# A change to a kernel

A Trainium2 kernel in raw Bass. Each change is traced through the code before it is run; then its result is given, and at the end why.

## The inputs

From the reference program:

~~~python
D_MODEL = 2048
BATCH = 1
SEQ = 256
DEPTH = 1
GRID_W = 64
CTX_LEN = 256
NA_HEADS = 8
NA_HEAD_DIM = 128
NA_WIDTH = NA_HEADS * NA_HEAD_DIM
NA_WIN_ROWS = 8
NA_WIN_COLS = 16
DIFF_HEADS = 8
DIFF_HEAD_DIM = 64
DIFF_V_DIM = 2 * DIFF_HEAD_DIM
DIFF_QK_WIDTH = DIFF_HEADS * 2 * DIFF_HEAD_DIM
DIFF_V_WIDTH = DIFF_HEADS * DIFF_V_DIM
N_QKV = 3 * NA_WIDTH + 2 * DIFF_QK_WIDTH + DIFF_V_WIDTH
N_GATE = 2 * D_MODEL
D_FF = 5632
CONV_WIDTH = 3
Q_BLOCK = 128
ROPE_BASE = 10000.0
EPS = 1e-6
kernel_name = "hybrid_natten_diffattn_convffn_dit_block"
_drawn_inputs = setup_inputs
def setup_inputs(seed: int = 0) -> dict:
    key = jax.random.key(seed)
    ks = jax.random.split(key, 24)
    f = jnp.float32
    nrm = lambda k, shp, s: jax.random.normal(k, shp, f) * s
    return {
        "x": nrm(ks[0], (BATCH, SEQ, D_MODEL), 1.0),
        "c": nrm(ks[1], (BATCH, D_MODEL), 1.0),
        "ctx": nrm(ks[2], (BATCH, CTX_LEN, D_MODEL), 1.0),
        "c_ctx": nrm(ks[3], (D_MODEL,), 1.0),
        "ada_w": nrm(ks[4], (DEPTH, D_MODEL, 6 * D_MODEL), 0.5 * D_MODEL ** -0.5),
        "ada_b": nrm(ks[5], (DEPTH, 6 * D_MODEL), 0.02),
        "norm1_g": 1.0 + nrm(ks[6], (DEPTH, D_MODEL), 0.05),
        "w_in": nrm(ks[7], (DEPTH, D_MODEL, N_QKV + N_GATE), D_MODEL ** -0.5),
        "na_rpb": nrm(ks[8], (DEPTH, NA_HEADS, 2 * NA_WIN_ROWS - 1, 2 * NA_WIN_COLS - 1), 0.1),
        "diff_lambda": nrm(ks[9], (DEPTH, 4, DIFF_HEAD_DIM), 0.1),
        "diff_norm_g": 1.0 + nrm(ks[10], (DEPTH, DIFF_V_DIM), 0.05),
        "w_branch_a": nrm(ks[11], (DEPTH, NA_WIDTH, D_MODEL), NA_WIDTH ** -0.5),
        "w_branch_b": nrm(ks[12], (DEPTH, DIFF_V_WIDTH, D_MODEL), DIFF_V_WIDTH ** -0.5),
        "w_out": nrm(ks[13], (DEPTH, D_MODEL, D_MODEL), D_MODEL ** -0.5),
        "norm2_g": 1.0 + nrm(ks[14], (DEPTH, D_MODEL), 0.05),
        "ffn_w_up": nrm(ks[15], (DEPTH, D_MODEL, 2 * D_FF), D_MODEL ** -0.5),
        "ffn_conv_w": nrm(ks[16], (DEPTH, CONV_WIDTH, 2 * D_FF), CONV_WIDTH ** -0.5),
        "ffn_conv_b": nrm(ks[17], (DEPTH, 2 * D_FF), 0.02),
        "ffn_w_down": nrm(ks[18], (DEPTH, D_FF, D_MODEL), D_FF ** -0.5),
        "final_norm_g": 1.0 + nrm(ks[19], (D_MODEL,), 0.05),
    }
def setup_inputs(seed=0):
    import zlib
    import numpy as np
    out = dict(_drawn_inputs(seed))
    spreads = {}
    factors = {'norm1_g': 8.0,
     'na_rpb': 8.0,
     'diff_lambda': 8.0,
     'diff_norm_g': 7.314,
     'norm2_g': 3.541,
     'ffn_conv_b': 8.0}
    for name, (base, spread) in spreads.items():
        noise = np.random.default_rng([zlib.crc32(name.encode()), seed]).standard_normal(out[name].shape)
        drawn = base * np.exp(spread * noise) if base else spread * noise
        out[name] = __import__('jax').numpy.asarray(drawn.astype(out[name].dtype))
    for name, factor in factors.items():
        out[name] = (out[name] * factor).astype(out[name].dtype)
    return out
~~~

## The kernel

This version passes the check below. Parts that the changes do not touch are left out, as marked.

~~~python
import math
from contextlib import ExitStack
import numpy as np
import concourse.bass as bass
from concourse import mybir
F32 = mybir.dt.float32
F32R = mybir.dt.float32r
ACT = mybir.ActivationFunctionType
ALU = mybir.AluOpType
AX = mybir.AxisListType
P = 128
D = 2048
SEQ = 256
GRID_W = 64
# ... lines 15 to 25 left out
MAP_DIM = 64
D_FF = 5632
TAPS = 3
EPS = 1e-6
# ... lines 30 to 33 left out
KC = D // P
TOK = SEQ // P
UNIT = 1024
GROUP = 512
TILES = GROUP // P
SLOTS = 8
SPLIT_SLOTS = 4
ADA_SLOTS = 4
FF_TILES = D_FF // P
FF_GROUPS = D_FF // GROUP
# ... lines 44 to 54 stand in the diff
QUARTERS = 4
SHARE = KC // QUARTERS
def head_units():
    units = [("ada", 0, kc) for kc in range(KC)]
    for q in range(1, QUARTERS):
        units += [("ada", q, kc) for kc in range(KC // 2)] + [("k", 2 * q - 2)]
        units += [("ada", q, kc) for kc in range(KC // 2, KC)] + [("k", 2 * q - 1)]
# ... lines 62 to 72 stand in the diff
C_IDENT, C_ROT, C_COS, C_SIN, C_MASK = 0, 128, 256, 512, 768
C_ALL = 832
V_C, V_CC, V_ADAB, V_N1, V_N2, V_CONV, V_CONVB, V_DNG = 0, 16, 32, 128, 144, 160, 424, 512
V_ALL = 513
def shape_constants():
# ... lines 78 to 93 left out
    col = np.arange(P) % GRID_W
# ... lines 95 to 98 left out
def block_program(nc, x, c, ctx, c_ctx, ada_w, ada_b, norm1_g, w_in, na_rpb, diff_lambda, diff_norm_g,
# ... lines 100 to 103 left out
    def place(name, at, shape, dtype=F32):
        return nc.alloc_sbuf_tensor_at(name, shape, dtype, offset=base + at)
    raw = place("raw", 0, [P, SLOTS, UNIT])
    w_hi = place("w_hi", 32 * kb, [P, SPLIT_SLOTS, UNIT], F32R)
    w_lo = place("w_lo", 48 * kb, [P, SPLIT_SLOTS, UNIT], F32R)
# ... lines 109 to 123 left out
    tokens = place("tokens", arena, [P, 2 * TOK, D])
# ... lines 125 to 132 left out
    g1_rows = place("g1_rows", arena + 32 * kb, [P, D])
    y = place("y", arena + 40 * kb, [P, TOK, GROUP])
    x2_normed = place("x2_normed", arena, [P, TOK, D])
    modulated2 = place("modulated2", arena + 16 * kb, [P, 4, 2, SEQ])
    hidden = place("hidden", arena, [P, FF_TILES, SEQ])
    att = 172 * kb
    aT = place("aT", att, [P, HEADS, SEQ])
# ... lines 140 to 146 stand in the diff
    scores = place("scores", tmp, [P, 3, 2 * SEQ])
    na_pT = place("na_pT", tmp + 6 * kb, [P, 2 * TOK, P])
    diff_e = place("diff_e", tmp, [P, 2, 2, 2 * SEQ])
    diff_sq = place("diff_sq", tmp, [P, HEADS * TOK, HD])
    bT = place("bT", tmp, [P, HEADS, SEQ])
    sig_a = place("sig_a", tmp, [P, TOK, GROUP])
    sig_b = place("sig_b", tmp + 4 * kb, [P, TOK, GROUP])
    f_hi = place("f_hi", tmp, [P, SPLIT_SLOTS, SEQ], F32R)
    f_lo = place("f_lo", tmp + 4 * kb, [P, SPLIT_SLOTS, SEQ], F32R)
    squares_out = place("squares_out", lat, [P, UNIT])
    final_tmp = place("final_tmp", con + 16 * kb, [P, TOK, D])
    at = 200 * kb
    def keep(name, shape, dtype=F32):
        nonlocal at
        t = place(name, at, shape, dtype)
        at += (4 * int(np.prod(shape[1:])) + 31) // 32 * 32
# ... lines 163 to 172 stand in the diff
    gain2 = keep("gain2", [P, KC])
    ones = keep("ones", [P, 1])
    rms1 = keep("rms1", [P, 2 * TOK])
    row_max = keep("row_max", [P, 3, 2])
    row_sum = keep("row_sum", [P, 3, 2])
    lam = keep("lam", [P, 2])
    warm = keep("warm", [P, 1])
    rms_o = keep("rms_o", [P, HEADS * TOK])
    dng = keep("dng", [P, 1])
    ssq2 = keep("ssq2", [P, TOK, 4])
# ... lines 183 to 190 left out
    ident = consts[:, C_IDENT:C_IDENT + P]
    rpb_pad = nc.dram_tensor("rpb_pad", [HEADS * RPB_ROWS, PAD_ROW], F32)
    ps = nc.alloc_psum_tensor("ps", [P, 8, GROUP], F32)
    with ExitStack() as es:
        def sem(name):
            return es.enter_context(nc.semaphore(name))
        def sems(name, n):
            return [sem(f"{name}{i}") for i in range(n)]
        raw_landed = sems("raw_landed", SLOTS)
        hi_ready = sems("hi_ready", SLOTS)
        lo_ready = sems("lo_ready", SLOTS)
        used = sems("used", SLOTS)
# ... lines 203 to 205 left out
        rows2_landed = sem("rows2_landed")
        tokens_landed = sem("tokens_landed")
        ctx_landed = sem("ctx_landed")
        vecs_turned = sem("vecs_turned")
        vecs_ready = sem("vecs_ready")
# ... lines 211 to 213 left out
        c_ready = sem("c_ready")
        lam_landed = sem("lam_landed")
        lam_step = sem("lam_step")
        lam_exp = sem("lam_exp")
        lam_ready = sem("lam_ready")
        squares1 = sem("squares1")
        rms1_step = sem("rms1_step")
# ... lines 221 to 233 stand in the diff
        mod_ready = sem("mod_ready")
        half_read = sem("half_read")
        kv_read = sem("kv_read")
        q_read = sem("q_read")
# ... lines 238 to 321 left out
        w_in_v = w_in[0].rearrange("(k p) n -> p k n", p=P)
# ... lines 323 to 341 left out
        def is_first(j):
            return isinstance(j, int) and j == 0
        @block.sync
        def _(sp):
            def load(j, s, src, parts=2):
                if not is_first(j):
                    sp.wait_ge(lo_ready[s], j)
                dst = raw[:, s, :].rearrange("p (a n) -> p a n", a=parts)
                sp.dma_start(dst, src).then_inc(raw_landed[s], 16)
# ... lines 351 to 371 stand in the diff
                cols = [g * GROUP + (col - GROUP) for col in (GATE_A, GATE_B, 0)]
                for n in range(2):
                    for s in range(SLOTS):
                        load(jobs[n], s, w_in_v[:, 2 * s:2 * s + 2, bass.ds(cols[n], GROUP)])
                col = cols[2]
                for s in range(SLOTS):
                    src = (pa_v, pb_v)[s // 4]
                    load(jobs[2], s, src[:, 2 * (s % 4):2 * (s % 4) + 2, bass.ds(col, GROUP)])
            with sp.Fori(1, D // GROUP + 1) as g:
                job, col = sp.snap(g + (JOB_OUT - 1)), g * GROUP - GROUP
# ... lines 382 to 389 left out
            with sp.Fori(1, FF_GROUPS) as g:
                job = sp.snap(g + (JOB_DOWN - 1))
                rows = [TILES * g + (t - TILES) for t in range(TILES)]
# ... lines 393 to 395 left out
            for s in range(SLOTS):
                row, half = FF_TILES - TILES + s % TILES, s // TILES
                load(JOB_DOWN + FF_GROUPS - 1, s, down_v[:, row:row + 1, UNIT * half:UNIT * (half + 1)], parts=1)
            for t, half, ready, count in ((0, 0, out_ready, 1), (0, 1, out_ready, 2), (1, 0, out1_ready, 1),
                                          (1, 1, out_ready, 3)):
                at = slice(half * UNIT, (half + 1) * UNIT)
                sp.wait_ge(ready, count)
                sp.dma_start(out[0, t * P:(t + 1) * P, at], final_tmp[:, t, at]).then_inc(out_stored, 16)
            sp.wait_ge(out_stored, 16 * 2 * TOK)
        @block.gpsimd
        def _(pool):
# ... lines 407 to 423 left out
            pool.wait_ge(mod1_ready, QUARTERS)
# ... lines 425 to 447 left out
            pool.dma_start(x2[:], x[0].rearrange("(t p) n -> p t n", p=P)).then_inc(x2_landed, 16)
            pool.wait_ge(used[7], JOB_OUT)
            pool.dma_start(final_rows[:], final_norm_g.rearrange("(a n) -> a n", a=1).to_broadcast([P, D]))\
                .then_inc(final_landed, 16)
# ... lines 452 to 458 stand in the diff
                    act.wait_ge(used[s + SPLIT_SLOTS], j)
                act.copy(w_hi[:, s % SPLIT_SLOTS, :], raw[:, s, :]).then_inc(hi_ready[s], 1)
            def warm_up(func):
                act.activation(warm[:], ones[:], func)
            def by_row(vector):
                return vector.rearrange("a (k p) -> (a k) p", p=P)
            act.dma_start(param_rows[0:96, 1, :], by_row(ada_b)).then_inc(rows2_landed, 16)
            act.dma_start(param_rows[96:96 + KC, 1, :], by_row(norm1_g)).then_inc(rows2_landed, 16)
            act.dma_start(param_rows[96 + KC:P, 1, :], by_row(norm2_g)).then_inc(rows2_landed, 16)
            for tap in range(TAPS):
                act.dma_start(param_rows[0:2 * FF_TILES, 2 + tap, :], by_row(ffn_conv_w[0, tap:tap + 1, :]))\
                    .then_inc(rows2_landed, 16)
            act.dma_start(param_rows[0:2 * FF_TILES, 5, :], by_row(ffn_conv_b)).then_inc(rows2_landed, 16)
            act.dma_start(param_rows[2 * FF_TILES:2 * FF_TILES + 1, 5, :], diff_norm_g).then_inc(rows2_landed, 16)
            act.wait_ge(ones_ready, 1)
# ... lines 474 to 482 stand in the diff
                act.activation(junk[:], tokens[:, t, :], ACT.Square, accum_out=rms1[:, t:t + 1]).then_inc(squares1, 1)
            def root1(st):
                act.wait_ge(rms1_step, 3 * st + 1)
                part = rms1[:, st * TOK:(st + 1) * TOK]
# ... lines 487 to 497 stand in the diff
                if kc >= 4:
                    act.wait_ge(hT_ready, kc - 3)
                for st in range(2):
                    act.activation(modulated[:, kc % 4, st, :], ps[:, turn_bank(kc), st * SEQ:(st + 1) * SEQ],
                                   ACT.Identity, bias=shift1[:, st, kc:kc + 1],
                                   scale=gain1[:, st, kc:kc + 1]).then_inc(modulated_ready, 1)
            def read_result(j):
                kind, col = PROJECTIONS[j - JOB_NA]
                g = (col // GROUP) % 2
                b = 4 * (j % 2)
                act.wait_ge(used[7], j + 1)
                if kind == "k":
                    act.copy(kT[:, TILES * g:TILES * (g + 1), :], ps[:, b:b + 4, :]).then_inc(kv_read, 1)
                elif kind == "v":
                    act.copy(v_sb[:, :, g * GROUP:(g + 1) * GROUP], ps[:, b:b + 4, :])\
# ... lines 513 to 557 stand in the diff
                        round_hi(j, s)
                    if s == 3:
                        read_result(j - 1)
            for s in range(SPLIT_SLOTS - 1):
                round_hi(JOB_DIFF, s)
# ... lines 563 to 579 left out
            for n in range(N):
# ... lines 581 to 587 left out
                act.copy(na_pT[:], ps[:, 6 + n % 2, :].rearrange("p (a b) -> p a b", a=4)).then_inc(na_pT_ready, 1)
            for j in range(JOB_DIFF, JOB_MERGE):
                for s in range(SLOTS):
# ... lines 591 to 594 left out
                    if s == 4 and j == JOB_MERGE - 1:
                        act.wait_ge(na_out, HEADS * TOK)
                        act.copy(aT_hi[:], aT[:]).then_inc(aT_hi_ready, 1)
# ... lines 598 to 611 left out
            for n in range(N):
# ... lines 613 to 619 left out
                if n >= 1:
                    act.wait_ge(df_summed, n)
                    act.copy(diff_o[:, n - 1, :], ps[:, 6 + (n - 1) % 2, 0:P]).then_inc(df_out, 1)
            act.wait_ge(df_summed, N)
            act.copy(diff_o[:, N - 1, :], ps[:, 6 + (N - 1) % 2, 0:P]).then_inc(df_out, 1)
# ... lines 625 to 627 left out
            act.activation(rms_o[:], rms_o[:], ACT.Sqrt).then_inc(o_step, 1)
# ... lines 629 to 636 left out
            act.copy(bT_hi[:], bT[:]).then_inc(bT_hi_ready, 1)
# ... lines 638 to 641 left out
            def merge_group(g, first):
# ... lines 643 to 647 left out
                for s in range(SLOTS):
                    if not first or s >= 2:
                        round_hi(j + 1, s)
                    if s == 3:
                        act.wait_ge(used[7], j + 1)
# ... lines 653 to 707 left out
            def conv_begin(n, b):
                act.wait_ge(used[7], n + JOB_UP + 1)
                if not is_first(n):
                    act.wait_ge(conv_done, n)
                act.copy(conv_in[:], ps[:, b:b + 4, 0:SEQ]).then_inc(up_half_read, 1)
            def conv_middle(n, tile, dst):
                act.wait_ge(up_read, n + 1)
                for t in range(TILES):
                    act.activation(dst[:, t, :], conv_in[:, t, :], ACT.Identity,
                                   bias=vecs[:, bass.ds(tile + (V_CONVB + t), 1)],
                                   scale=vecs[:, bass.ds(tile + (V_CONV + 88 + t), 1)]).then_inc(conv_mid, 1)
# ... lines 719 to 746 left out
            def f_high(i, t, first):
                if not first:
                    act.wait_ge(used[2 * t + 1], i + JOB_DOWN)
# ... lines 750 to 767 left out
            for half in range(2):
                for t in range(TOK):
                    if half or t:
                        act.wait_ge(squares3, TOK * half + t)
                    act.wait_ge(x3_ready, TOK * half + t + 1)
                    act.activation(squares_out[:], x2[:, t, half * UNIT:(half + 1) * UNIT], ACT.Square,
                                   accum_out=ssq3[:, t, half:half + 1]).then_inc(squares3, 1)
                    if half == 1:
                        act.wait_ge(rms3_step, 4 * t + 2)
                        act.activation(rms3[:, t:t + 1], rms3[:, t:t + 1], ACT.Sqrt).then_inc(rms3_step, 1)
            act.wait_ge(rms3_step, 8)
            act.wait_ge(x3_weighted, TOK)
            part = final_tmp[:, 1, 0:UNIT]
            act.mul(part, part, rms3[:, 1:2]).then_inc(out1_ready, 1)
        @block.vector
        def _(dve):
            def split_lo(j, s):
                dve.wait_ge(hi_ready[s], j + 1)
                dve.tensor_tensor(w_lo[:, s % SPLIT_SLOTS, :], raw[:, s, :], w_hi[:, s % SPLIT_SLOTS, :],
                                  ALU.subtract).then_inc(lo_ready[s], 1)
            steps = 0
            def step(ins):
                nonlocal steps
                steps += 1
# ... lines 792 to 798 stand in the diff
            dve.wait_ge(exp_c_ready, 1)
# ... lines 800 to 826 stand in the diff
            def split_modulated(kc):
                dve.wait_ge(modulated_ready, 2 * kc + 2)
                dve.tensor_copy(hT[:, :, 0, kc, :], modulated[:, kc % 4, :, :]).then_inc(hT_hi_ready, 1)
                dve.wait_ge(hT_hi_ready, kc + 1)
                dve.tensor_tensor(hT[:, :, 1, kc, :], modulated[:, kc % 4, :, :], hT[:, :, 0, kc, :],
                                  ALU.subtract).then_inc(hT_ready, 1)
            def ada_step(g, kc):
                slot, turns = kc // 2 % ADA_SLOTS, KC // 2 // ADA_SLOTS
                dve.wait_ge(ada_landed[slot], 16 * (turns * g + kc // 2 // ADA_SLOTS + 1))
                raw_columns = ada_raw[:, slot, kc % 2, :]
# ... lines 837 to 842 left out
                else:
                    dve.wait_ge(ada_summed, KC * g + kc)
                    dve.scalar_tensor_tensor(acc, raw_columns, silu_c[:, kc:kc + 1], acc,
                                             ALU.mult, ALU.add).then_inc(ada_summed, 1)
            def read_mod(j):
                groups = ada_groups(j - 1)
                if groups:
                    first, n = 4 * groups[0], 4 * len(groups)
                    dve.wait_ge(mod_summed, groups[-1] + 1)
                    dve.tensor_tensor(mod[:, first:first + n], ps[:, ada_bank(j), 0:n],
                                      vecs[:, V_ADAB + 2 * KC + first:V_ADAB + 2 * KC + first + n],
                                      ALU.add).then_inc(mod_ready, len(groups))
            def read_result(j):
                kind, col = PROJECTIONS[j - JOB_NA]
                if kind != "q":
                    return
                g = (col // GROUP) % 2
                b = 4 * (j % 2)
                q = qT[:, TILES * g:TILES * (g + 1), :]
                dve.wait_ge(half_read, g + 1 + (2 if j >= JOB_DIFF else 0))
                dve.tensor_tensor(q, q, ps[:, b:b + 4, SEQ:2 * SEQ], ALU.add).then_inc(q_read, 1)
            def ada_steps(j, s):
                steps = [(g, kc) for g in ada_groups(j) for kc in range(KC)]
# ... lines 866 to 871 stand in the diff
                                         lam_in[:, (2 * m + 1) * MAP_DIM:(2 * m + 2) * MAP_DIM], 1.0, 0.0,
                                         ALU.mult, ALU.add, lam[:, m:m + 1]).then_inc(lam_step, 1)
# ... lines 874 to 930 stand in the diff
                        read_mod(j)
                    if j > JOB_NA + 1 or s >= 2:
                        split_lo(j, s)
# ... lines 934 to 936 left out
            for s in range(SPLIT_SLOTS - 1):
                split_lo(JOB_DIFF, s)
# ... lines 939 to 968 left out
            for n in range(N):
                dve.wait_ge(na_exp, n + 1)
                dve.reciprocal(row_sum[:, n % 3, 0:1], row_sum[:, n % 3, 0:1]).then_inc(na_recip, 1)
# ... lines 972 to 981 left out
            def rope(n):
# ... lines 983 to 987 left out
                dve.tensor_tensor(rope_tmp[:, n % 2, :, :], ps[:, b, :].rearrange("p (a q) -> p a q", a=2), sin,
                                  ALU.mult).then_inc(rope_sin, 1)
                dve.tensor_tensor(x, x, cos, ALU.mult).then_inc(rope_cos, 1)
                dve.wait_ge(rope_sin, n + 1)
                dve.wait_ge(rope_cos, n + 1)
                dve.tensor_tensor(x, x, rope_tmp[:, n % 2, :, :], ALU.add).then_inc(roped, 1)
            for j in range(JOB_DIFF, JOB_MERGE):
                for s in range(SLOTS):
# ... lines 996 to 1004 left out
                    if j == JOB_MERGE - 1:
                        if s == 7:
                            dve.wait_ge(aT_hi_ready, 1)
                            dve.tensor_tensor(aT_lo[:], aT[:], aT_hi[:], ALU.subtract).then_inc(aT_ready, 1)
# ... lines 1009 to 1023 left out
            for n in range(N):
                dve.wait_ge(df_exp, 2 * n + 2)
                dve.reciprocal(row_sum[:, n % 3, :], row_sum[:, n % 3, :]).then_inc(df_recip, 1)
# ... lines 1027 to 1151 left out
            def conv_sides(n, tile, dst):
# ... lines 1153 to 1158 left out
                for t in range(TILES):
                    ins = dve.scalar_tensor_tensor(dst[:, t, 0:SEQ - 1], conv_in[:, t, 1:SEQ],
# ... lines 1161 to 1191 left out
            def down_job(i, first, last=False):
                for s in range(SLOTS):
                    split_lo(i + JOB_DOWN, s)
                    t = s if last else s // 2
                    if (last and s < TILES) or (not last and s % 2 == 0):
                        dve.wait_ge(f_hi_ready, TILES * i + t + 1)
                        dve.tensor_tensor(f_lo[:, t:t + 1, :], hidden[:, bass.ds(TILES * i + t, 1), :],
                                          f_hi[:, t:t + 1, :], ALU.subtract).then_inc(f_lo_ready, 1)
                    if first:
                        up_steps(FF_GROUPS - 1, s)
            def add_down(half):
                at = slice(half * UNIT, (half + 1) * UNIT)
                for t in range(TOK):
                    if half:
                        if t == 0:
                            dve.wait_ge(down_tile, 1)
                        else:
                            dve.wait_ge(used[7], JOB_DOWN + FF_GROUPS)
                    b = 4 * half + 2 * t
                    dve.tensor_tensor(final_tmp[:, t, at], ps[:, b:b + 2, :].rearrange("p a n -> p (a n)"),
                                      g2_rows[:, at], ALU.mult).then_inc(out3_gated, 1)
                    dve.wait_ge(out3_gated, 2 * half + t + 1)
                    dve.tensor_tensor(x2[:, t, at], x2[:, t, at], final_tmp[:, t, at], ALU.add)\
                        .then_inc(x3_ready, 1)
            def weigh(half, t):
                at = slice(half * UNIT, (half + 1) * UNIT)
                dve.wait_ge(x3_ready, TOK * half + t + 1)
# ... lines 1219 to 1225 left out
            dve.wait_ge(used[3], JOB_DOWN + FF_GROUPS)
# ... lines 1227 to 1231 left out
            for t in range(TOK):
                factor = rms3[:, t:t + 1]
                dve.wait_ge(squares3, TOK + t + 1)
                dve.tensor_reduce(factor, ssq3[:, t, :], AX.X, ALU.add).then_inc(rms3_step, 1)
                dve.wait_ge(rms3_step, 4 * t + 1)
                dve.tensor_scalar(factor, factor, 1.0 / D, EPS, ALU.mult, ALU.add).then_inc(rms3_step, 1)
                weigh(1, t)
                dve.wait_ge(rms3_step, 4 * t + 3)
                dve.reciprocal(factor, factor).then_inc(rms3_step, 1)
                dve.wait_ge(rms3_step, 4 * t + 4)
                dve.wait_ge(x3_weighted, TOK + t + 1)
                for half in ((0, 1), (1,))[t]:
                    part = final_tmp[:, t, half * UNIT:(half + 1) * UNIT]
                    dve.tensor_scalar(part, part, factor, None, ALU.mult).then_inc(out_ready, 1)
        @block.tensor
        def _(pe):
            def take(j, s):
                pe.wait_ge(lo_ready[s], j + 1)
            def row4(s):
                return s % SPLIT_SLOTS
            pe.wait_ge(ident_landed, 16)
# ... lines 1253 to 1267 stand in the diff
                    pe.wait_ge(normed1, 2 * TOK)
                if kc >= 2:
                    pe.wait_ge(modulated_ready, 2 * (kc - 1))
                if kc % SHARE == 1:
                    pe.wait_ge(mod1_ready, kc // SHARE + 1)
                for t in range(2 * TOK):
                    mm = pe.transpose(ps[:, turn_bank(kc), t * P:(t + 1) * P], tokens[:, t, kc * P:(kc + 1) * P],
                                      ident)
                mm.then_inc(tokens_turned, 1)
            def turn_mod(q):
                pe.wait_ge(mod_rows_ready, q + 1)
# ... lines 1279 to 1296 stand in the diff
                pe.matmul(o, w_hi[:, row4(slot), at], hT[:, :, 0, kc, :], start=(kc == 0), stop=False)
                pe.matmul(o, w_hi[:, row4(slot), at], hT[:, :, 1, kc, :], start=False, stop=False)
                return pe.matmul(o, w_lo[:, row4(slot), at], hT[:, :, 0, kc, :], start=False, stop=(kc == KC - 1))
            def unit_k(s, slot, t, b):
                for i in range(2):
                    mm = products_k(slot, t, b, 2 * s + i, i)
# ... lines 1303 to 1319 stand in the diff
                                turn_tokens(KC - 3)
# ... lines 1321 to 1337 stand in the diff
                            turn_mod(q)
                        if since == 4:
                            turn_tokens(kc + 1)
                        if since == 7:
                            turn_tokens(kc + 2)
                    elif q < QUARTERS - 1:
                        if since == 1:
                            turn_tokens(kc + 1)
                        if since == 5:
# ... lines 1347 to 1349 left out
            def sum_mod(g, j):
                b, col = ada_bank(j), TILES * ada_groups(j - 1).index(g)
# ... lines 1352 to 1388 left out
            def df_scores(n):
# ... lines 1390 to 1393 left out
                for m in range(2):
                    half = slice(m * MAP_DIM, (m + 1) * MAP_DIM)
                    pe.matmul(ps[:, 2 * (n % 2) + m, :], qT[half, h, t * P:(t + 1) * P], kT[half, h, :],
                              start=True, stop=True).then_inc(df_scored, 1)
            def projection(j):
                kind, _ = PROJECTIONS[j - JOB_NA]
# ... lines 1400 to 1407 left out
                for s in range(SLOTS):
# ... lines 1409 to 1423 left out
                    mm.then_inc(used[s], 1)
# ... lines 1425 to 1505 left out
            def part(t):
                return lambda kc, n: t[:, kc, n * P:(n + 1) * P]
            def spread(n, col, b):
                for kc in range(KC):
                    mm = pe.matmul(ps[:, b + kc // 4, (kc % 4) * P:(kc % 4 + 1) * P],
                                   mod[:, col + kc:col + kc + 1].to_broadcast([P, P]), ident,
                                   start=True, stop=True)
                mm.then_inc(n, 1)
# ... lines 1514 to 1595 left out
            def both(kc):
                return h2T[:, kc, :, :]
# ... lines 1598 to 1618 left out
            def down_job(i, first, last):
                for s in range(SLOTS):
                    take(i + JOB_DOWN, s)
                    half, t = divmod(s, TILES) if last else (s % 2, s // 2)
# ... lines 1623 to 1660 left out
~~~

## The check

Each version is built for the chip and then run in the instruction-level simulator with its race detector on. The run must end, and the outputs must be finite and agree with the reference within bounds. A version can fail by a data race, a semaphore race, a deadlock, NaN or inf, wrong values, a read of memory that it has not written, or a refusal by the build. The simulator fills memory that was never written with NaN and refuses most reads of bytes that still belong to an earlier tile.

## Change 1, to the kernel above

~~~diff
--- before.py
+++ after.py
@@ -44,11 +44,11 @@
 QA, KA, VA, QB, KB, VB = (n * WIDTH for n in range(6))
 GATE_A = 6 * WIDTH
 GATE_B = GATE_A + D
-JOB_NA = 8
-JOB_DIFF = 14
-JOB_MERGE = 20
-JOB_OUT = 32
-JOB_UP = 36
+JOB_NA = 0
+JOB_DIFF = 6
+JOB_MERGE = 12
+JOB_OUT = 24
+JOB_UP = 28
 JOB_DOWN = JOB_UP + 2 * FF_GROUPS
 PROJECTIONS = [("k", KA), ("k", KA + GROUP), ("v", VA), ("v", VA + GROUP), ("q", QA), ("q", QA + GROUP),
                ("k", KB), ("k", KB + GROUP), ("v", VB), ("v", VB + GROUP), ("q", QB), ("q", QB + GROUP)]
@@ -62,11 +62,18 @@
     return units + [("k", 2 * QUARTERS - 2), ("k", 2 * QUARTERS - 1)]
 HEAD = head_units()
 ENDS = [HEAD.index(("ada", q, KC - 1)) for q in range(QUARTERS)]
-ADA_BANKS = (0, 4, 4, 4)
+ADA_BANKS = (0, 4, 5, 4)
+PIECES = 2
+PIECE = UNIT // PIECES
+PIECE_AT = [32 * n for n in range(PIECES)]
 MOD_BANK = 6
+def ada_before(u):
+    return sum(kind == "ada" for kind, *_ in HEAD[:u])
+def loads_before(j, s):
+    return HEAD.index(("k", s)) // SLOTS if isinstance(j, int) and j == 0 else len(HEAD) // SLOTS - 1 + j
 def turn_bank(kc):
     return 7 - kc % 2
-ADA_JOBS = [9, 9, 10, 10, 11, 11, 12, 13, 14, 14, 15, 15, 16, 16, 17, 17]
+ADA_JOBS = [1, 1, 2, 2, 3, 3, 4, 5, 6, 6, 7, 7, 8, 8, 9, 9]
 ADA_GROUPS = len(ADA_JOBS)
 ADA_BEFORE_NA = sum(j < JOB_DIFF for j in ADA_JOBS)
 ADA_FIRST_COL = 2 * D
@@ -140,7 +147,7 @@
     diff_o = place("diff_o", att, [P, HEADS * TOK, HD])
     ada_acc = place("ada_acc", att + 8 * kb, [P, 2, GROUP])
     ada_raw = place("ada_raw", att + 12 * kb, [P, ADA_SLOTS, 2, GROUP])
-    mod_rows = place("mod_rows", att, [4, 2, UNIT])
+    mod_rows = place("mod_rows", att, [PIECE_AT[-1] + 2, 2, PIECE])
     x2 = place("x2", att, [P, TOK, D])
     tmp = 192 * kb
     param_rows = place("param_rows", tmp, [P, 6, P])
@@ -163,10 +170,9 @@
         return t
     consts = keep("consts", [P, C_ALL])
     vecs = keep("vecs", [P, V_ALL])
-    c_parts = keep("c_parts", [P, 4 * KC + P], F32R)
+    c_pair = keep("c_pair", [P, 2 * KC + 32])
     silu_c = keep("silu_c", [P, 2 * KC])
     exp_c = keep("exp_c", [P, 2 * KC])
-    mod_sums = keep("mod_sums", [P, 2 * SHARE, 2])
     gain1 = keep("gain1", [P, 2, KC])
     shift1 = keep("shift1", [P, 2, KC])
     mod = keep("mod", [P, 4 * ADA_GROUPS])
@@ -221,13 +227,13 @@
         normed1 = sem("normed1")
         mod_rows_ready = sem("mod_rows_ready")
         mod_cols_ready = sem("mod_cols_ready")
-        mod_cols_summed = sem("mod_cols_summed")
         mod1_step = sem("mod1_step")
         mod1_ready = sem("mod1_ready")
         tokens_turned = sem("tokens_turned")
         modulated_ready = sem("modulated_ready")
         hT_hi_ready = sem("hT_hi_ready")
         hT_ready = sem("hT_ready")
+        ada1_used = sem("ada1_used")
         ada_landed = sems("ada_landed", ADA_SLOTS)
         ada_summed = sem("ada_summed")
         mod_summed = sem("mod_summed")
@@ -351,21 +357,32 @@
             sp.dma_start(ident, constants[:, C_IDENT:C_IDENT + P]).then_inc(ident_landed, 16)
             sp.dma_start(param_rows[0:16, 0, :], c.rearrange("a (k p) -> (a k) p", p=P)).then_inc(rows_landed, 16)
             sp.dma_start(param_rows[16:32, 0, :], c_ctx.rearrange("(k p) -> k p", p=P)).then_inc(rows_landed, 16)
-            sp.dma_start(tokens[:, 0:TOK, :], x[0].rearrange("(t p) n -> p t n", p=P)).then_inc(tokens_landed, 16)
-            sp.dma_start(tokens[:, TOK:2 * TOK, :],
-                         ctx[0].rearrange("(t p) n -> p t n", p=P)).then_inc(ctx_landed, 16)
             shift_scale = ada_w[0][:, 0:2 * D].rearrange("(k p) (b n) -> p k b n", p=P, b=2)
             for u, (kind, *unit) in enumerate(HEAD):
+                slot, last = u % SLOTS, u - SLOTS
+                if last >= 0 and HEAD[last][0] == "ada":
+                    sp.wait_ge(ada1_used, ada_before(last) + 1)
                 if kind == "ada":
                     q, kc = unit
-                    load(u // SLOTS, u % SLOTS, shift_scale[:, kc, :, GROUP * q:GROUP * (q + 1)])
+                    if last >= 0 and HEAD[last][0] == "k":
+                        sp.wait_ge(lo_ready[slot], 1)
+                    sp.dma_start(raw[:, slot, :].rearrange("p (a n) -> p a n", a=2),
+                                 shift_scale[:, kc, :, GROUP * q:GROUP * (q + 1)]).then_inc(raw_landed[slot], 16)
                 else:
                     s, = unit
-                    load(u // SLOTS, u % SLOTS, w_in_v[:, 2 * s:2 * s + 2, KA:KA + GROUP])
-                if u == SLOTS:
+                    load(0, s, w_in_v[:, 2 * s:2 * s + 2, KA:KA + GROUP])
+                if u == 5:
+                    sp.dma_start(tokens[:, 0:TOK, :],
+                                 x[0].rearrange("(t p) n -> p t n", p=P)).then_inc(tokens_landed, 16)
+                if u == 8:
+                    sp.dma_start(tokens[:, TOK:2 * TOK, :],
+                                 ctx[0].rearrange("(t p) n -> p t n", p=P)).then_inc(ctx_landed, 16)
+                if u == KC:
                     sp.dma_start(consts[:, P:C_ALL], constants[:, P:C_ALL]).then_inc(consts_landed, 16)
             for n, (_, col) in list(enumerate(PROJECTIONS))[1:]:
                 for s in range(SLOTS):
+                    if n == 1 and s == 0:
+                        sp.wait_ge(ada1_used, ada_before(len(HEAD)))
                     load(JOB_NA + n, s, w_in_v[:, 2 * s:2 * s + 2, col:col + GROUP])
             with sp.Fori(1, D // GROUP + 1) as g:
                 jobs = [sp.snap(3 * g + (JOB_MERGE - 3 + n)) for n in range(3)]
@@ -452,7 +469,7 @@
         @block.scalar
         def _(act):
             def round_hi(j, s):
-                act.wait_ge(raw_landed[s], 16 * j + 16)
+                act.wait_ge(raw_landed[s], 16 * loads_before(j, s) + 16)
                 if s >= SPLIT_SLOTS:
                     act.wait_ge(used[s - SPLIT_SLOTS], j + 1)
                 elif not is_first(j):
@@ -474,9 +491,6 @@
             warm_up(ACT.Exp)
             act.wait_ge(vecs_ready, 1)
             act.activation(exp_c[:], vecs[:, V_C:V_C + 2 * KC], ACT.Exp, scale=-1.0).then_inc(exp_c_ready, 1)
-            act.wait_ge(lam_step, 2)
-            act.activation(lam[:], lam[:], ACT.Exp).then_inc(lam_exp, 1)
-            warm_up(ACT.Sqrt)
             def square_tokens(t):
                 if t:
                     act.wait_ge(squares1, t)
@@ -487,11 +501,10 @@
                 act.activation(part, part, ACT.Sqrt).then_inc(rms1_step, 1)
             def read_mod_rows(q):
                 u, b = ENDS[q], ADA_BANKS[q]
-                act.wait_ge(used[u % SLOTS], u // SLOTS + 1)
+                act.wait_ge(ada1_used, ada_before(u) + 1)
                 if q >= 2:
                     act.wait_ge(mod_cols_ready, q - 1)
-                act.copy(mod_rows[:, q % 2, :].rearrange("p (a n) -> p a n", a=2), ps[0:4, b:b + 2, :])\
-                    .then_inc(mod_rows_ready, 1)
+                act.copy(mod_rows[:, q % 2, :], ps[0:PIECE_AT[-1] + 2, b, 0:PIECE]).then_inc(mod_rows_ready, 1)
             def modulate(kc):
                 act.wait_ge(mod1_ready, kc // SHARE + 1)
                 act.wait_ge(tokens_turned, kc + 1)
@@ -513,45 +526,30 @@
                         .then_inc(kv_read, 1)
                 else:
                     act.copy(qT[:, TILES * g:TILES * (g + 1), :], ps[:, b:b + 4, 0:SEQ]).then_inc(half_read, 1)
-            act.wait_ge(tokens_landed, 16)
-            square_tokens(0)
-            square_tokens(1)
-            root1(0)
-            act.wait_ge(ctx_landed, 16)
-            square_tokens(2)
-            square_tokens(3)
-            root1(1)
-            for u in range(len(HEAD) + 2):
-                round_hi(u // SLOTS, u % SLOTS)
-                if u - 3 in ENDS:
-                    read_mod_rows(ENDS.index(u - 3))
-                for q in range(QUARTERS):
-                    kc, since = SHARE * q, u - ENDS[q]
-                    if q == 0:
-                        if since == 6:
-                            modulate(kc)
-                        if since == 7:
-                            modulate(kc + 1)
-                        if since == 9:
-                            modulate(kc + 2)
-                        if since == 12:
-                            modulate(kc + 3)
-                    elif q < QUARTERS - 1:
-                        if since == 4:
-                            modulate(kc)
-                        if since == 5:
-                            modulate(kc + 1)
-                        if since == 8:
-                            modulate(kc + 2)
-                        if since == 11:
-                            modulate(kc + 3)
-                    else:
-                        if since == 4:
-                            modulate(kc)
-                            modulate(kc + 1)
-                        if since == 5:
-                            modulate(kc + 2)
-                            modulate(kc + 3)
+            act.wait_ge(lam_step, 2)
+            act.activation(lam[:], lam[:], ACT.Exp).then_inc(lam_exp, 1)
+            warm_up(ACT.Sqrt)
+            for st in range(2):
+                act.wait_ge((tokens_landed, ctx_landed)[st], 16)
+                square_tokens(2 * st)
+                square_tokens(2 * st + 1)
+                root1(st)
+            for q in range(QUARTERS):
+                if q:
+                    round_hi(0, 2 * q - 1)
+                read_mod_rows(q)
+                if q == QUARTERS - 1:
+                    round_hi(0, 2 * q)
+                for kc in range(SHARE * q, SHARE * q + 2):
+                    modulate(kc)
+                if q == QUARTERS - 1:
+                    round_hi(0, 2 * q + 1)
+                for kc in range(SHARE * q + 2, SHARE * q + 4):
+                    modulate(kc)
+                if q < QUARTERS - 1:
+                    round_hi(0, 2 * q)
+            for s in range(2):
+                round_hi(1, s)
             for j in range(JOB_NA + 1, JOB_DIFF):
                 for s in range(SLOTS):
                     if j > JOB_NA + 1 or s >= 2:
@@ -792,7 +790,7 @@
                 ins.then_inc(start_dve, 1)
                 dve.wait_ge(start_dve, steps)
             dve.memset(ones[:], 1.0).then_inc(ones_ready, 1)
-            step(dve.memset(c_parts[:].bitcast(F32), 0.0))
+            step(dve.memset(c_pair[:], 0.0))
             dve.wait_ge(vecs_turned, 1)
             dve.tensor_copy(vecs[:, 0:2 * KC], ps[:, 2, 0:2 * KC]).then_inc(vecs_ready, 1)
             dve.wait_ge(vecs_ready, 1)
@@ -800,27 +798,18 @@
             step(dve.tensor_scalar(exp_c[:], exp_c[:], 1.0, None, ALU.add))
             step(dve.reciprocal(exp_c[:], exp_c[:]))
             step(dve.tensor_tensor(silu_c[:], vecs[:, V_C:V_C + 2 * KC], exp_c[:], ALU.mult))
-            for st in range(2):
-                part = c_parts[:, 0:4 * KC].rearrange("p (k f) -> p f k", f=4)
-                step(dve.tensor_copy(part[:, 2 * st, :], silu_c[:, st * KC:(st + 1) * KC]))
-                dve.tensor_tensor(part[:, 2 * st + 1, :], silu_c[:, st * KC:(st + 1) * KC], part[:, 2 * st, :],
-                                  ALU.subtract).then_inc(c_ready, 1)
+            dve.tensor_copy(c_pair[:, 0:2 * KC].rearrange("p (k s) -> p s k", s=2),
+                            silu_c[:].rearrange("p (s k) -> p s k", s=2)).then_inc(c_ready, 1)
             def modulation1(q):
                 at = slice(SHARE * q, SHARE * (q + 1))
+                sums = ps[:, MOD_BANK, 0:4 * SHARE].rearrange("p (m k s) -> p m s k", m=2, s=2)
                 def spread(v):
                     return vecs[:, v + SHARE * q:v + SHARE * (q + 1)].unsqueeze(1).to_broadcast([P, 2, SHARE])
-                def both(m):
-                    return mod_sums[:, m * SHARE:(m + 1) * SHARE, :].rearrange("p k s -> p s k")
                 dve.wait_ge(mod_cols_ready, q + 1)
                 if q == 0:
                     dve.wait_ge(vecs_ready, 4)
-                else:
-                    dve.wait_ge(mod1_step, 2 * q)
-                dve.tensor_reduce(mod_sums[:], ps[:, MOD_BANK, 0:8 * SHARE].rearrange("p (n s f) -> p n s f", s=2, f=2),
-                                  AX.X, ALU.add).then_inc(mod_cols_summed, 1)
-                dve.wait_ge(mod_cols_summed, q + 1)
-                dve.tensor_tensor(gain1[:, :, at], both(1), spread(V_ADAB + KC), ALU.add).then_inc(mod1_step, 1)
-                dve.tensor_tensor(shift1[:, :, at], both(0), spread(V_ADAB), ALU.add).then_inc(mod1_step, 1)
+                dve.tensor_tensor(gain1[:, :, at], sums[:, 1], spread(V_ADAB + KC), ALU.add).then_inc(mod1_step, 1)
+                dve.tensor_tensor(shift1[:, :, at], sums[:, 0], spread(V_ADAB), ALU.add).then_inc(mod1_step, 1)
                 dve.wait_ge(mod1_step, 2 * q + 2)
                 dve.scalar_tensor_tensor(gain1[:, :, at], gain1[:, :, at], 1.0, spread(V_N1), ALU.add, ALU.mult)\
                     .then_inc(mod1_ready, 1)
@@ -866,6 +855,18 @@
                 n = len(steps) // SLOTS
                 for g, kc in steps[s * n:(s + 1) * n]:
                     ada_step(g, kc)
+            def mean_square1(st):
+                part = rms1[:, st * TOK:(st + 1) * TOK]
+                dve.wait_ge(squares1, TOK * (st + 1))
+                dve.tensor_scalar(part, part, 1.0 / D, EPS, ALU.mult, ALU.add).then_inc(rms1_step, 1)
+            def inverse_root1(st):
+                part = rms1[:, st * TOK:(st + 1) * TOK]
+                dve.wait_ge(rms1_step, 3 * st + 2)
+                dve.reciprocal(part, part).then_inc(rms1_step, 1)
+                dve.wait_ge(rms1_step, 3 * st + 3)
+            def norm_tokens(t):
+                dve.tensor_scalar(tokens[:, t, :], tokens[:, t, :], rms1[:, t:t + 1], None, ALU.mult)\
+                    .then_inc(normed1, 1)
             dve.wait_ge(lam_landed, 16)
             for m in range(2):
                 dve.tensor_tensor_reduce(lam_prod[:, m, :], lam_in[:, 2 * m * MAP_DIM:(2 * m + 1) * MAP_DIM],
@@ -874,57 +875,36 @@
             dve.wait_ge(lam_exp, 1)
             step(dve.tensor_tensor(lam[:, 0:1], lam[:, 1:2], lam[:, 0:1], ALU.subtract))
             dve.tensor_scalar(lam[:, 0:1], lam[:, 0:1], -LAMBDA_INIT, None, ALU.add).then_inc(lam_ready, 1)
+            mean_square1(0)
+            inverse_root1(0)
+            norm_tokens(0)
+            norm_tokens(1)
             dve.wait_ge(vecs_turned, 2)
             dve.tensor_copy(vecs[:, 2 * KC:512], ps[:, 3, 2 * KC:512]).then_inc(vecs_ready, 1)
             dve.tensor_copy(vecs[:, 512:513], ps[:, 2, 88:89]).then_inc(vecs_ready, 1)
             dve.wait_ge(vecs_ready, 3)
             dve.tensor_scalar(dng[:], vecs[:, V_DNG:V_DNG + 1], 1.0 - LAMBDA_INIT, None, ALU.mult)\
                 .then_inc(vecs_ready, 1)
-            def norm_tokens(st):
-                part = rms1[:, st * TOK:(st + 1) * TOK]
-                dve.wait_ge(squares1, TOK * (st + 1))
-                dve.tensor_scalar(part, part, 1.0 / D, EPS, ALU.mult, ALU.add).then_inc(rms1_step, 1)
-                dve.wait_ge(rms1_step, 3 * st + 2)
-                dve.reciprocal(part, part).then_inc(rms1_step, 1)
-                dve.wait_ge(rms1_step, 3 * st + 3)
-                for t in range(st * TOK, (st + 1) * TOK):
-                    dve.tensor_scalar(tokens[:, t, :], tokens[:, t, :], rms1[:, t:t + 1], None, ALU.mult)\
-                        .then_inc(normed1, 1)
-            norm_tokens(0)
-            norm_tokens(1)
-            for u in range(len(HEAD) + 2):
-                split_lo(u // SLOTS, u % SLOTS)
-                for q in range(QUARTERS):
-                    kc, since = SHARE * q, u - ENDS[q]
-                    if q == 0:
-                        if since == 3:
-                            modulation1(q)
-                        if since == 6:
-                            split_modulated(kc)
-                        if since == 7:
-                            split_modulated(kc + 1)
-                        if since == 9:
-                            split_modulated(kc + 2)
-                        if since == 12:
-                            split_modulated(kc + 3)
-                    elif q < QUARTERS - 1:
-                        if since == 4:
-                            modulation1(q)
-                            split_modulated(kc)
-                        if since == 5:
-                            split_modulated(kc + 1)
-                        if since == 8:
-                            split_modulated(kc + 2)
-                        if since == 11:
-                            split_modulated(kc + 3)
-                    else:
-                        if since == 4:
-                            modulation1(q)
-                            split_modulated(kc)
-                            split_modulated(kc + 1)
-                        if since == 5:
-                            split_modulated(kc + 2)
-                            split_modulated(kc + 3)
+            mean_square1(1)
+            inverse_root1(1)
+            norm_tokens(2)
+            norm_tokens(3)
+            for q in range(QUARTERS):
+                if q:
+                    split_lo(0, 2 * q - 1)
+                if q == QUARTERS - 1:
+                    split_lo(0, 2 * q)
+                modulation1(q)
+                for kc in range(SHARE * q, SHARE * q + 2):
+                    split_modulated(kc)
+                if q == QUARTERS - 1:
+                    split_lo(0, 2 * q + 1)
+                for kc in range(SHARE * q + 2, SHARE * q + 4):
+                    split_modulated(kc)
+                if q < QUARTERS - 1:
+                    split_lo(0, 2 * q)
+            for s in range(2):
+                split_lo(1, s)
             for j in range(JOB_NA + 1, JOB_DIFF):
                 for s in range(SLOTS):
                     if s == 3:
@@ -1253,15 +1233,7 @@
             pe.wait_ge(rows_landed, 32)
             pe.transpose(ps[:, 2, 0:2 * KC], param_rows[0:2 * KC, 0, :], consts[0:2 * KC, 0:2 * KC])\
                 .then_inc(vecs_turned, 1)
-            pe.wait_ge(rows2_landed, 128)
-            pe.wait_ge(vecs_ready, 1)
-            pe.transpose(ps[:, 3, V_ADAB:V_ADAB + P], param_rows[:, 1, :], ident)
-            for tap in range(TAPS):
-                pe.transpose(ps[:, 3, V_CONV + 88 * tap:V_CONV + 88 * (tap + 1)], param_rows[0:88, 2 + tap, :],
-                             consts[0:88, 0:88])
-            pe.transpose(ps[:, 3, V_CONVB:V_CONVB + 88], param_rows[0:88, 5, :], consts[0:88, 0:88])
-            pe.transpose(ps[:, 2, 0:89], param_rows[0:89, 5, :], consts[0:89, 0:89]).then_inc(vecs_turned, 1)
-            pe.wait_ge(c_ready, 2)
+            pe.wait_ge(c_ready, 1)
             pe.wait_ge(ones_ready, 1)
             def turn_tokens(kc):
                 if kc == 0:
@@ -1279,18 +1251,19 @@
                 if q:
                     pe.wait_ge(modulated_ready, 2 * SHARE * q)
                 for n in range(2 * SHARE):
-                    mm = pe.transpose(ps[:, MOD_BANK, 4 * n:4 * n + 4], mod_rows[:, q % 2, n * P:(n + 1) * P],
-                                      consts[0:4, 0:4])
+                    at, col = PIECE_AT[n * P // PIECE], n * P % PIECE
+                    mm = pe.transpose(ps[:, MOD_BANK, 2 * n:2 * n + 2], mod_rows[at:at + 2, q % 2, col:col + P],
+                                      consts[at:at + 2, at:at + 2])
                 mm.then_inc(mod_cols_ready, 1)
             def unit_ada(u, q, kc):
-                if kc == 0 and q:
-                    pe.wait_ge(mod_rows_ready, q)
-                for half in range(2):
-                    for w in (w_hi, w_lo):
-                        mm = pe.matmul(ps[:, ADA_BANKS[q] + half, :], c_parts[:, 4 * kc:4 * kc + P],
-                                       w[:, row4(u % SLOTS), half * GROUP:(half + 1) * GROUP],
-                                       start=(kc == 0 and w is w_hi), stop=(kc == KC - 1 and w is w_lo))
-                return mm
+                slot = u % SLOTS
+                if kc == 0 and q == QUARTERS - 1:
+                    pe.wait_ge(mod_rows_ready, q - 1)
+                pe.wait_ge(raw_landed[slot], 16 * (u // SLOTS) + 16)
+                for n, at in enumerate(PIECE_AT):
+                    mm = pe.matmul(ps[at:at + 32, ADA_BANKS[q], 0:PIECE], c_pair[:, 2 * kc:2 * kc + 32],
+                                   raw[:, slot, n * PIECE:(n + 1) * PIECE], start=(kc == 0), stop=(kc == KC - 1))
+                mm.then_inc(ada1_used, 1)
             def products_k(slot, t, b, kc, i):
                 o = ps[:, b + t, :].rearrange("p (a n) -> p a n", a=2)
                 at = slice(i * GROUP + t * P, i * GROUP + (t + 1) * P)
@@ -1303,17 +1276,16 @@
                 return mm
             for u, (kind, *unit) in enumerate(HEAD):
                 if kind == "ada":
-                    take(u // SLOTS, u % SLOTS)
-                    mm = unit_ada(u, *unit)
+                    unit_ada(u, *unit)
                 else:
                     s, = unit
                     if s == 0:
                         pe.wait_ge(vecs_ready, 3)
                     if s < SLOTS - 2:
                         pe.wait_ge(hT_ready, 2 * s + 2)
-                        take(u // SLOTS, u % SLOTS)
+                        take(0, s)
                         for t in range(TILES):
-                            mm = unit_k(s, u % SLOTS, t, 0)
+                            mm = unit_k(s, s, t, 0)
                             if s % 2 and t == 0:
                                 turn_mod((s + 1) // 2)
                             if s == SLOTS - 3 and t == 2:
@@ -1321,17 +1293,26 @@
                             if s == 0 and t == 1:
                                 turn_tokens(3)
                     else:
-                        take(u // SLOTS, u % SLOTS)
+                        take(0, s)
                         for i in range(2):
                             pe.wait_ge(hT_ready, 2 * s + i + 1)
                             for t in range(TILES):
-                                mm = products_k(u % SLOTS, t, 0, 2 * s + i, i)
+                                mm = products_k(s, t, 0, 2 * s + i, i)
                                 if s == SLOTS - 2 and t == 1:
                                     turn_tokens(KC - 2 + i)
-                mm.then_inc(used[u % SLOTS], 1)
+                    mm.then_inc(used[s], 1)
+                if u == 8:
+                    pe.wait_ge(rows2_landed, 128)
+                    pe.wait_ge(vecs_ready, 1)
+                    pe.transpose(ps[:, 3, V_ADAB:V_ADAB + P], param_rows[:, 1, :], ident)
+                    for tap in range(TAPS):
+                        pe.transpose(ps[:, 3, V_CONV + 88 * tap:V_CONV + 88 * (tap + 1)], param_rows[0:88, 2 + tap, :],
+                                     consts[0:88, 0:88])
+                    pe.transpose(ps[:, 3, V_CONVB:V_CONVB + 88], param_rows[0:88, 5, :], consts[0:88, 0:88])
+                    pe.transpose(ps[:, 2, 0:89], param_rows[0:89, 5, :], consts[0:89, 0:89]).then_inc(vecs_turned, 1)
                 for q in range(QUARTERS):
                     kc, since = SHARE * q, u - ENDS[q]
-                    if since == -3:
+                    if since == (0 if q == 0 else -3):
                         turn_tokens(kc)
                     if q == 0:
                         if since == 2:
~~~

### Trace

1. The diff, hunk by hunk.
   - Job constants drop by 8: JOB_NA 0, JOB_DIFF 6, JOB_MERGE 12, JOB_OUT 24, JOB_UP 28. ADA_JOBS drops likewise.
   - ADA_BANKS becomes (0, 4, 5, 4). PIECE = 512 and PIECE_AT = [0, 32]. `ada_before` and `loads_before` are added.
   - `mod_rows` becomes [34, 2, 512]. `c_parts` becomes `c_pair` [P, 64] F32, and `mod_sums` goes.
   - Semaphore `mod_cols_summed` goes and `ada1_used` comes.
   - Sync: ada units load raw with waits on `ada1_used` or `lo_ready`. The token loads move to u == 5 and u == 8, and the constants load to u == KC.
   - Scalar: `round_hi` counts through `loads_before`. `read_mod_rows` waits on `ada1_used`. The unit loop becomes a loop over q.
   - Vector: `c_pair` is filled by one copy, `modulation1` reads PSUM directly, and the norm helpers are split. The unit loop becomes a loop over q.
   - Tensor: `unit_ada` multiplies raw directly, `turn_mod` transposes two-row pieces, the vector transposes move to u == 8, and `turn_tokens(0)` moves to since == 0.

2. Unit numbers from `head_units`, KC = 16. Units 0..15 are ada q0. Then 16..23 are ada q1, 24 is k0, 25..32 ada q1, 33 k1. Then 34..41, 42 k2, 43..50, 51 k3, and 52..59, 60 k4, 61..68, 69 k5, with 70 k6 and 71 k7. There are 72 units, 64 of them ada. ENDS = [15, 32, 50, 68]. Each k unit s falls in slot u % 8 = s: 24→0, 33→1, 42→2, 51→3, 60→4, 69→5, 70→6, 71→7. So `unit_k(s, s, t, 0)` names the right slot.

3. Do the landing counts match? Slot 0 before k0 has loads at u = 0, 8, 16, and `loads_before(0, 0)` = 24 // 8 = 3, so the wait is 64. Slot 7 before k7 has 8 loads, and 71 // 8 = 8. For j = 1, 72 // 8 - 1 + 1 = 9 earlier loads per slot. All agree.

4. Can a raw slot be overwritten early? At u = 8 sync waits `ada1_used` ≥ `ada_before(0) + 1` = 1. At u = 32 the previous user of slot 0 is k0, so it waits `lo_ready[0]` ≥ 1, reached only after `split_lo(0, 0)` has read raw. Job 1 waits `ada1_used` ≥ 64 before its first load. The increments sit on matmuls, which complete in program order by the Trainium skill's TensorE page. No overwrite.

5. Are the new operands legal and written? The stationary slice `c_pair[:, 2 * kc:2 * kc + 32]` ends at 62 of 64 columns. The memset goes through `step`, which waits, before the copy, so all 64 columns are finite. The output slices are 32 partitions × 512 fp32, one bank, in quadrants 0 and 1. By the skill's PSUM page `first_mm` clears only the quadrants written, so the two pieces with `start=(kc == 0)` do not clear each other. `read_mod_rows` reads partitions 0..33, all covered by the 0..63 written. `turn_mod` takes rows 0..1 and 32..33 with matching identity blocks.

6. Banks. q0 accumulates in bank 0, which k units also use. k0 waits `hT_ready` ≥ 2, and that follows modulation from the copied rows of bank 0. Banks 2 and 3 hold the vector transposes, and k0 waits `vecs_ready` ≥ 3. q3 reuses bank 4 after `mod_rows_ready` ≥ 2, i.e. after q1 was read. Bank 6 is shared by `turn_mod` and odd `turn_tokens`. The latter waits `mod1_ready` at kc % 4 == 1, and the next `turn_mod` waits `modulated_ready` ≥ 8q.

7. Does the start-up chain move? Vector's lambda products raise `lam_step` to 2, scalar takes the exp, vector goes on, then scalar squares tokens 0 and 1. `mean_square1(0)` gives `rms1_step` 1, scalar's root 2, vector's reciprocal 3. Vector then waits `vecs_turned` ≥ 2, raised by tensor after u == 8, and norms tokens 2 and 3 afterwards. Tensor does not need `normed1` until `turn_tokens(0)` at u = 15. No cycle there.

8. Now the order across q = 0. Which token turns has tensor issued before k0 at u = 24? `since` = u - 15. `turn_tokens(0)` comes at since 0, u = 15; `turn_mod(0)` at since 2, u = 17; `turn_tokens(1)` at since 4, u = 19; `turn_tokens(2)` at since 7, u = 22. For q = 1 the first is since -3, u = 29, after k0. So `tokens_turned` is 3 when tensor arrives at k0.

9. At k0, s = 0 < 6: tensor waits `hT_ready` ≥ 2, then `take(0, s)`, i.e. `lo_ready[0]` ≥ 1. Only inside the tile loop that follows stands `if s == 0 and t == 1:` `turn_tokens(3)`. The fourth turn is therefore behind `lo_ready[0]`.

10. Who raises `lo_ready[0]`? Vector, in `split_lo(0, 0)`, waiting for `hi_ready[0]` ≥ 1. In the vector loop at q = 0 the order is `modulation1(0)`, `split_modulated(0)`, `(1)`, `(2)`, `(3)`, and only then `if q < QUARTERS - 1: split_lo(0, 2 * q)`. Scalar's loop at q = 0 is `read_mod_rows(0)`, `modulate(0)`, `(1)`, `(2)`, `(3)`, then `round_hi(0, 0)`.

11. `modulate(3)` carries `act.wait_ge(tokens_turned, kc + 1)`, i.e. 4. Is another increment available? `tokens_turned` is raised once per `turn_tokens`, and step 8 leaves it at 3. Could scalar pass `round_hi(0, 0)` sooner? No other call for that slot of job 0 stands before it, and the removed unit loop had rounded u = 24 (since 9) before `modulate(kc + 3)` at since 12. The new loop reverses these.

12. The cycle is thus: tensor at k0 waits for `lo_ready[0]`; vector waits in `split_modulated(3)` for `modulated_ready` ≥ 8; scalar waits in `modulate(3)` for `tokens_turned` ≥ 4; that increment is in tensor's k0 body. Sync stalls too: at u = 32 it waits `lo_ready[0]` ≥ 1.

13. Does q = 1 share it? k2 is u = 42, while `turn_tokens(5)` is at u = 33; the call at since 5 (u = 37) and what follows is left out. It does not matter, as q = 0 is met first.

14. Weighing: the counts, banks and operands checked close, and nothing earlier shows a race or an unwritten read. The wait cycle of steps 8 to 12 rests on printed lines and in-order queues, and it occurs on every schedule. The forecast is a run that stops at k0 with three engines waiting on one another.

Verdict before the run: it deadlocks (chance of passing: 4 in 100).

### Result

The version failed with a data race.

~~~text
PsumBankConflict: PSUM bank conflict (core 0): PE WRITE(ps) and the earlier PE WRITE(ps) both use PSUM bank 6, partitions 0-31, and nothing orders them: the earlier instruction is PE instruction #51 and engine PE is only synchronized with PE instructions through #39. PSUM collision: two Tensor Engine matmuls from different row tiles (stationary operands at SBUF partitions 0 and 32, tiling mode 32x128) write the same PSUM bank quadrant (partitions 0-127 and 0-127) without ordering. The PE array runs different row tiles of one tiling mode concurrently; on trn2 this is NRT error 1004 (PSUM_COLLISION) at 4 or more fp32 columns per matmul and silently wrong sums at 1-2 columns.
Prior Instruction I-4938 :  PE Matmult out=[dt.float32@ps_set+3078:[[4096, 128], [1, 2]]] in=[dt.float32@consts_97_set:[[832, 2], [1, 2]], dt.float32@mod_rows_83_set+384:[[1024, 2], [1, 128]]] start_tensor_calc=True stop_tensor_calc=True is_transpose=True tile_size=(32, 128) tile_position=(0, 0) 
Current Instruction I-4939 :  PE Matmult out=[dt.float32@ps_set+3080:[[4096, 128], [1, 2]]] in=[dt.float32@consts_97_set+26656:[[832, 2], [1, 2]], dt.float32@mod_rows_83_set+32768:[[1024, 2], [1, 128]]] start_tensor_calc=True stop_tensor_calc=True is_transpose=True tile_size=(32, 128) tile_position=(32, 0) 
~~~

## Trying a fix

The message names two transposes of `turn_mod(0)`. The earlier reads `mod_rows` from partition 0, the later from partition 32, so their row tiles are (0, 0) and (32, 0). They write two columns each of bank 6, over all 128 partitions, and queue order does not order different row tiles of one tiling mode. `PIECE_AT` with the sliced transpose in `turn_mod` set it off. Rows 0 to 33 are all written, so one 34-row transpose per 128 columns, spaced 64 columns apart, puts every write in one row tile; `modulation1` must then read with that spacing. No spare bank or semaphore is needed. The wait cycle of steps 8 to 12 lies behind this stop: `round_hi(0, 0)` and `split_lo(0, 0)` must precede the waits that need turn 3. Moving both after the first two token chunks also mends q = 1 and 2, if they share the cycle.

~~~diff
--- before.py
+++ after.py
@@ -545,8 +545,8 @@
                 if q == QUARTERS - 1:
                     round_hi(0, 2 * q + 1)
+                if q < QUARTERS - 1:
+                    round_hi(0, 2 * q)
                 for kc in range(SHARE * q + 2, SHARE * q + 4):
                     modulate(kc)
-                if q < QUARTERS - 1:
-                    round_hi(0, 2 * q)
             for s in range(2):
                 round_hi(1, s)
@@ -803,5 +803,5 @@
             def modulation1(q):
                 at = slice(SHARE * q, SHARE * (q + 1))
-                sums = ps[:, MOD_BANK, 0:4 * SHARE].rearrange("p (m k s) -> p m s k", m=2, s=2)
+                sums = ps[:, MOD_BANK, 0:64 * SHARE].rearrange("p (k m f) -> p m f k", m=2, f=32)
                 def spread(v):
                     return vecs[:, v + SHARE * q:v + SHARE * (q + 1)].unsqueeze(1).to_broadcast([P, 2, SHARE])
@@ -809,6 +809,8 @@
                 if q == 0:
                     dve.wait_ge(vecs_ready, 4)
-                dve.tensor_tensor(gain1[:, :, at], sums[:, 1], spread(V_ADAB + KC), ALU.add).then_inc(mod1_step, 1)
-                dve.tensor_tensor(shift1[:, :, at], sums[:, 0], spread(V_ADAB), ALU.add).then_inc(mod1_step, 1)
+                dve.tensor_tensor(gain1[:, :, at], sums[:, 1, 0:2, :], spread(V_ADAB + KC), ALU.add)\
+                    .then_inc(mod1_step, 1)
+                dve.tensor_tensor(shift1[:, :, at], sums[:, 0, 0:2, :], spread(V_ADAB), ALU.add)\
+                    .then_inc(mod1_step, 1)
                 dve.wait_ge(mod1_step, 2 * q + 2)
                 dve.scalar_tensor_tensor(gain1[:, :, at], gain1[:, :, at], 1.0, spread(V_N1), ALU.add, ALU.mult)\
@@ -900,8 +902,8 @@
                 if q == QUARTERS - 1:
                     split_lo(0, 2 * q + 1)
+                if q < QUARTERS - 1:
+                    split_lo(0, 2 * q)
                 for kc in range(SHARE * q + 2, SHARE * q + 4):
                     split_modulated(kc)
-                if q < QUARTERS - 1:
-                    split_lo(0, 2 * q)
             for s in range(2):
                 split_lo(1, s)
@@ -1251,8 +1253,8 @@
                 if q:
                     pe.wait_ge(modulated_ready, 2 * SHARE * q)
-                for n in range(2 * SHARE):
-                    at, col = PIECE_AT[n * P // PIECE], n * P % PIECE
-                    mm = pe.transpose(ps[:, MOD_BANK, 2 * n:2 * n + 2], mod_rows[at:at + 2, q % 2, col:col + P],
-                                      consts[at:at + 2, at:at + 2])
+                rows = PIECE_AT[-1] + 2
+                for n in range(SHARE):
+                    mm = pe.transpose(ps[:, MOD_BANK, 64 * n:64 * n + rows], mod_rows[:, q % 2, n * P:(n + 1) * P],
+                                      consts[0:rows, 0:rows])
                 mm.then_inc(mod_cols_ready, 1)
             def unit_ada(u, q, kc):
~~~

All four transposes start at partition 0 and fit in 226 columns of bank 6; the view reads only columns 0, 1, 32 and 33 of each 64. The load of u = 24 needs tensor only through u = 16, so the earlier `round_hi(0, 0)` adds no cycle, and k0 can reach `turn_tokens(3)`. The open risk is a later fault in left-out lines or the order of matmuls behind k0, since the run never got there. Chance of passing: 77 in 100.

The patched version passed the check.

The pass bears out the patch as a whole; it was not run on a chip, and neither hunk group was tested alone. It cures the race: every `turn_mod` transpose starts at partition 0. It gives up the two-row transposes and puts `round_hi(0, 2 * q)` and `split_lo(0, 2 * q)` ahead of the last two chunks. "must precede" is too strong: `turn_tokens(3)` before `take(0, s)` would also break the cycle. "also mends q = 1 and 2" guesses at left-out lines.

## Why change 1 failed

The deciding rule is in the message and on the Trainium skill's PSUM page: TensorE writes from different row tiles of one tiling mode may not use one bank × quadrant at the same time, and queue order does not keep them apart. Before the change each transpose took four rows at partition 0 with `consts[0:4, 0:4]`, so there was one row tile. The hazard is a chip's, not only the checker's: the page measured silently wrong sums at 1-2 columns per matmul, and each transpose here writes two.

For the second fault the rule is that in-order queues deadlock when their waits form a cycle, each waiting for an increment that stands behind the next one's wait. The removed loops kept clear of it: they had `round_hi` and `split_lo` for u = 24 before token chunk 3.

The trace in hindsight. Step 5 left the gap, though its sentence on the rows is true. It closed "`turn_mod` takes rows 0..1 and 32..33 with matching identity blocks" on the alignment of data and identity, and did not ask whether transposes on one queue need further order. Step 6 looked at bank 6 only between `turn_mod` and `turn_tokens`, never inside `turn_mod`. Step 14's claim that the banks close is therefore false, as is its claim that nothing earlier shows a race: `turn_mod(0)` runs at u = 17, before k0 at u = 24. The verdict expected the failure but named the wrong kind, a deadlock instead of a data race.

The cycle of steps 8 to 12 does follow from the printed lines. It is a second fault by the code, but no run showed it: the race stopped the first run, and the patched version, which ended its run, has the order changed.

To carry over. When a change moves matmul or transpose operands to another start partition, work out each one's row tile and check that two row tiles of one tiling mode never write the same PSUM bank and quadrant without a wait or an explicit drain between them.
